# A change to a kernel

A Trainium2 kernel in Tile. Each change is traced through the code before it is run; then its result is given, and at the end why.

## The inputs

From the reference program:

~~~python
D_MODEL = 2048
BATCH = 1
SEQ = 256
DEPTH = 1
N_MEM = 256
RET_HEADS = 8
RET_QK_DIM = 128
RET_V_DIM = 256
D_RET_QK = RET_HEADS * RET_QK_DIM
D_RET_V = RET_HEADS * RET_V_DIM
RET_CHUNK = 128
RNN_WIDTH = D_MODEL
RNN_BLOCKS = 16
RNN_BLOCK = RNN_WIDTH // RNN_BLOCKS
RNN_CONV = 4
RG_C = 8.0
XA_HEADS = 4
XA_HEAD_DIM = D_MODEL // XA_HEADS
D_FF = 5632
FFN_CONV = 3
ROPE_BASE = 10000.0
NORM_EPS = 1e-6
GN_EPS = 1e-5
MAX_POS_OFFSET = 1024
kernel_name = "hybrid_retention_rglru_gated_merge"
~~~

The reference program's inputs, by name, type and shape:

~~~text
x: float32 [1, 256, 2048]
mem: float32 [1, 256, 2048]
positions: int32 [1, 256]
norm_mix_w: float32 [1, 2048]
w_in: float32 [1, 2048, 14336]
ret_gn_w: float32 [1, 2048]
rnn_conv_w: float32 [1, 4, 2048]
rnn_conv_b: float32 [1, 2048]
rg_w_a: float32 [1, 16, 128, 128]
rg_b_a: float32 [1, 2048]
rg_w_x: float32 [1, 16, 128, 128]
rg_b_x: float32 [1, 2048]
rg_lambda: float32 [1, 2048]
w_proj_ret: float32 [1, 2048, 2048]
w_proj_rnn: float32 [1, 2048, 2048]
w_mix_out: float32 [1, 2048, 2048]
norm_xa_w: float32 [1, 2048]
norm_mem_w: float32 [1, 2048]
xa_w_q: float32 [1, 2048, 2048]
xa_w_k: float32 [1, 2048, 2048]
xa_w_v: float32 [1, 2048, 2048]
xa_w_o: float32 [1, 2048, 2048]
norm_ffn_w: float32 [1, 2048]
ffn_w_up: float32 [1, 2048, 11264]
ffn_conv_w: float32 [1, 3, 11264]
ffn_conv_b: float32 [1, 11264]
ffn_w_down: float32 [1, 5632, 2048]
final_norm_w: float32 [2048]
~~~

## The kernel

This version passes the check below.

~~~python
from contextlib import ExitStack
import numpy as np
import concourse.bass as bass
import concourse.tile as tile
from concourse import mybir
from concourse._compat import with_exitstack
F32 = mybir.dt.float32
F32R = mybir.dt.float32r
I32 = mybir.dt.int32
AF = mybir.ActivationFunctionType
ALU = mybir.AluOpType
AX = mybir.AxisListType
P = 128
D = 2048
S = 256
NT = D // P
HEADS = 8
DK = 128
DV = 256
XH = 4
XD = D // XH
FF = 5632
NF = FF // P
BW = 512
KC = 4
KH = 2
RAW_BUFS = 3
PART_BUFS = 6
AHEAD = 2
WARM = 8
URGENT = 5
EPS = 1e-6
GN_EPS = 1e-5
FF_PARTS = [4, 4, 3]
O_Q, O_K, O_V, O_G = 0, 1024, 2048, 4096
O_XR, O_YR, O_GA, O_GB = 6144, 8192, 10240, 12288
C_ID, C_INVF, C_SIGN, C_DEC = 0, 128, 129, 130
C_WIDTH = 130 + HEADS * S
def constants():
    c = np.zeros((P, C_WIDTH), np.float32)
    c[:, C_ID : C_ID + P] = np.eye(P, dtype=np.float32)
    half = DK // 2
    inv = np.float32(10000.0) ** (
        -np.arange(half, dtype=np.float32) * np.float32(2.0) / np.float32(DK)
    )
    c[:, C_INVF] = np.concatenate([inv, inv])
    c[:, C_SIGN] = np.where(np.arange(P) < half, 1.0, -1.0)
    rel = np.arange(S, dtype=np.float64)[None, :] - np.arange(P, dtype=np.float64)[:, None]
    for h in range(HEADS):
        lg = np.log1p(-(2.0 ** (-5.0 - h)))
        dec = np.where(rel >= 0, np.exp(lg * np.maximum(rel, 0.0)), 0.0) * DK**-0.5
        c[:, C_DEC + h * S : C_DEC + (h + 1) * S] = dec
    return c
@with_exitstack
def hybrid_layer(
    ctx: ExitStack,
    tc: tile.TileContext,
    x: bass.AP,
    mem: bass.AP,
    positions: bass.AP,
    w_in: bass.AP,
    rg_w_a: bass.AP,
    rg_w_x: bass.AP,
    w_proj_ret: bass.AP,
    w_proj_rnn: bass.AP,
    w_mix_out: bass.AP,
    xa_w_q: bass.AP,
    xa_w_k: bass.AP,
    xa_w_v: bass.AP,
    xa_w_o: bass.AP,
    ffn_w_up: bass.AP,
    ffn_w_down: bass.AP,
    final_norm_w: bass.AP,
    consts: bass.AP,
    x_t: bass.AP,
    mem_t: bass.AP,
    by_feature: bass.AP,
    out: bass.AP,
):
    nc = tc.nc
    act, dve, pe, pool, sp = nc.scalar, nc.vector, nc.tensor, nc.gpsimd, nc.sync
    cp = ctx.enter_context(tc.tile_pool(name="cp", bufs=1))
    wp = ctx.enter_context(tc.tile_pool(name="wp", bufs=2))
    bp = ctx.enter_context(tc.tile_pool(name="bp", bufs=27))
    tp = ctx.enter_context(tc.tile_pool(name="tp", bufs=10))
    sp_ = ctx.enter_context(tc.tile_pool(name="sp", bufs=2))
    pm = ctx.enter_context(tc.tile_pool(name="pm", bufs=3, space=bass.MemoryType.PSUM))
    px = ctx.enter_context(tc.tile_pool(name="px", bufs=2, space=bass.MemoryType.PSUM))
    count = [0]
    def nm(s):
        count[0] += 1
        return f"{s}_{count[0]}"
    def big(shape, dt=F32, s="b"):
        return bp.tile(shape, dt, tag="big", name=nm(s))
    def tmp(s="t"):
        return tp.tile([P, 2, S], F32, tag="tmp", name=nm(s))
    def acc():
        return pm.tile([P, 2, BW], F32, tag="acc", name=nm("acc"))
    def small(shape=(P, 2, S)):
        return px.tile(list(shape), F32, tag="sm", name=nm("sm"))
    def load_rows(src, c, cs=slice(0, BW), t=None):
        if t is None:
            t = big([P, 2, BW], s="nat")
        rows = src[0].rearrange("(t p) d -> p t d", p=P)
        sp.dma_start(out=t[:, :, cs], in_=rows[:, :, c * BW + cs.start : c * BW + cs.stop])
        return t
    NF2 = 2 * NF
    pa = cp.tile([P, P], F32, name="pa")
    pb = cp.tile([P, 80], F32, name="pb")
    pf = cp.tile([P, 4, NF2], F32, name="pf")
    act.dma_start(out=pa, in_=by_feature[:, 0:P])
    cid = cp.tile([P, C_DEC], F32, name="cid")
    ident = cid[:, C_ID : C_ID + P]
    invf = cid[:, C_INVF : C_INVF + 1]
    sign = cid[:, C_SIGN : C_SIGN + 1]
    ones = cp.tile([P, P], F32, name="ones")
    dve.memset(ones, 1.0)
    mhalf = cp.tile([P, 8], F32, name="mhalf")
    dve.memset(mhalf, -0.5)
    early = sp_.tile([P, 1], F32, tag="pt3", bufs=2, name="early")
    act.activation(early, ones[:, 0:1], AF.Identity, scale=ones[:, 1:2])
    warm = px.tile([P, 2, S], F32, tag="sm", name="warm")
    for _ in range(WARM):
        pe.matmul(warm[:, 0, 0:P], ones, ones, start=True, stop=True)
    w0 = w_in[0]
    plan = []
    for g in range(2):
        for c in (O_Q, O_K):
            plan += [(w0, 0, NT, c + g * BW), (w0, 0, NT, O_V + g * 1024 + (c == O_K) * BW)]
        plan += [(w0, 0, NT, O_G + g * 1024 + b * BW) for b in range(2)]
    for b in range(4):
        plan += [(w0, 0, NT, c + b * BW) for c in (O_XR, O_YR)]
    for c, w in ((O_GB, w_proj_rnn[0]), (O_GA, w_proj_ret[0])):
        for b in range(4):
            plan += [(w0, 0, NT, c + b * BW), (w, 0, NT, b * BW)]
    plan += [(w_mix_out[0], 0, NT, b * BW) for b in range(4)]
    plan += [(w, 0, NT, b * BW) for b in range(4) for w in (xa_w_k[0], xa_w_q[0])]
    plan += [(w, 0, NT, b * BW) for w in (xa_w_v[0], xa_w_o[0]) for b in range(4)]
    b0 = 0
    for nb_ in FF_PARTS:
        for b in range(b0, b0 + nb_):
            plan += [(ffn_w_up[0], 0, NT, c + b * BW) for c in (0, FF)]
        plan += [(ffn_w_down[0], b0 * BW, 4 * nb_, b * BW) for b in range(4)]
        b0 += nb_
    stream = [(w, row + k * P, c) for w, row, nk, c in plan for k in range(0, nk, KC)]
    ahead, taken, gemms = [], [0], [0]
    xin = []
    def load_x(n):
        while len(xin) < n:
            t = big([P, 2, BW], s="nat")
            rows = x[0].rearrange("(t p) d -> p t d", p=P)
            c = len(xin) * BW
            act.dma_start(out=t, in_=rows[:, :, c : c + BW])
            xin.append(t)
    def prefetch(n):
        while len(ahead) < n and taken[0] < len(stream):
            w, row, c = stream[taken[0]]
            taken[0] += 1
            raw = wp.tile([P, KC, BW], F32, tag="raw", bufs=RAW_BUFS, name=nm("raw"))
            src = w[row : row + KC * P, c : c + BW].rearrange("(k p) n -> p k n", p=P)
            first = taken[0] == 1
            if taken[0] <= 4:
                xs.load(2 * taken[0] - 1)
            for a, b in ((0, 1), (1, 2), (2, 4)) if first else ((0, 2), (2, 4)) if taken[0] <= 3 else ((0, 4),):
                sp.dma_start(out=raw[:, a:b, :], in_=src[:, a:b, :])
                if a == 0 and taken[0] <= 4:
                    xs.load(2 * taken[0])
            if first:
                sp.dma_start(out=cid, in_=consts[:, 0:C_DEC])
                sp.dma_start(out=pb, in_=by_feature[:, P : P + 80])
                sp.dma_start(out=pf.rearrange("p a n -> p (a n)"), in_=by_feature[:, P + 80 :])
            parts = []
            for k in range(0, KC, KH):
                if taken[0] <= 4:
                    xs[2 * (taken[0] - 1) + k // KH]
                hi = wp.tile([P, KH, BW], F32R, tag="hi", bufs=PART_BUFS, name=nm("hi"))
                lo = wp.tile([P, KH, BW], F32R, tag="lo", bufs=PART_BUFS, name=nm("lo"))
                for cs in (slice(k, k + 1), slice(k + 1, k + 2)) if first and k == 0 else (slice(k, k + KH),):
                    ds = slice(cs.start - k, cs.stop - k)
                    if first and k == 0:
                        dve.tensor_copy(hi[:, ds], raw[:, cs, :])
                    else:
                        act.copy(hi[:, ds], raw[:, cs, :])
                    dve.tensor_tensor(
                        out=lo[:, ds], in0=raw[:, cs, :], in1=hi[:, ds].bitcast(F32), op=ALU.subtract
                    )
                parts.append((hi, lo))
            ahead.append(((row, c), parts))
            if taken[0] >= 4:
                load_x(min(4, 2 * (taken[0] - 3)))
    pending, step = [], [0]
    def later(n, fn):
        pending.append((step[0] + n + 1, fn))
    def chunks(nk, w, row, c):
        w_, row_, nk_, c_ = plan[gemms[0]]
        assert (row_, nk_, c_) == (row, nk, c) and w_.tensor is w.tensor, (gemms[0], row, nk, c)
        gemms[0] += 1
        for k in range(0, nk, KC):
            prefetch(1)
            (r_, c_), parts = ahead.pop(0)
            assert (r_, c_) == (row + k * P, c)
            prefetch(AHEAD)
            yield k, parts
            step[0] += 1
            due = [p for p in pending if p[0] <= step[0]]
            pending[:] = [p for p in pending if p[0] > step[0]]
            for _, fn in due:
                fn()
    def gemm_t(w, row, st, nk, col):
        accs = [acc(), acc()]
        first = gemms[0] == 0
        phase = 0
        for k0, parts in chunks(nk, w, row, col):
            last = k0 + KC >= nk
            for pr in range(2):
                if first and k0 == 0:
                    runs = [[(t, kk, j) for t in (0, 1)] for kk in range(KC) for j in range(2)]
                else:
                    if k0 == 0:
                        phase = 0
                    elif last:
                        phase = 1
                    runs = [[(t, kk, j) for j in range(2) for kk in range(KC)] for t in (phase, 1 - phase)]
                    phase = 1 - phase
                for t, kk, j in (r for run in runs for r in run):
                    k = k0 + kk
                    sx = st[k // 2][:, k % 2, :]
                    part = parts[kk // KH][t][:, kk % KH, (2 * pr + j) * P : (2 * pr + j + 1) * P]
                    a = accs[pr][:, j, :]
                    if t == 1:
                        a, sx = a[:, S:BW], sx[:, 0:S]
                    pe.matmul(
                        a, part, sx, start=k == 0 and t == 0, stop=k == nk - 1 and t == 0, skip_group_check=True
                    )
                if pr == 0 and not last:
                    st[(k0 + KC) // 2 + 1]
        return accs
    def products_n(o, sx, hi, lo, tt, start, stop):
        h = sx[:, tt * P : (tt + 1) * P]
        l = sx[:, S + tt * P : S + (tt + 1) * P]
        pe.matmul(o, h, hi, start=start, stop=False)
        pe.matmul(o, l, hi, start=False, stop=False)
        pe.matmul(o, h, lo, start=False, stop=stop)
    def gemm_n(w, row, st, nk, col):
        a = acc()
        for k0, parts in chunks(nk, w, row, col):
            for tt in range(2):
                for kk in range(KC):
                    k = k0 + kk
                    hi, lo = (t[:, kk % KH, :] for t in parts[kk // KH])
                    products_n(a[:, tt, :], st[k // 2][:, k % 2, :], hi, lo, tt, k == 0, k == nk - 1)
        return a
    def product(o, l, r, start, stop):
        for i, (a, b) in enumerate(((l[0], r[0]), (l[0], r[1]), (l[1], r[0]))):
            pe.matmul(o, a, b, start=start and i == 0, stop=stop and i == 2, skip_group_check=True)
    def halves(t, j, cs=slice(0, S)):
        return t[:, j, cs], t[:, j, S + cs.start : S + cs.stop]
    def transposed(rows):
        for k in range(0, rows.shape[2], 2 * P):
            t = small()
            for j in range(2):
                for tt in range(2):
                    pe.transpose(
                        t[:, j, tt * P : (tt + 1) * P], rows[:, tt, k + j * P : k + (j + 1) * P], ident
                    )
            yield t
    def joined(a, s="j"):
        c = tmp("c")
        o = tmp(s)
        with tc.high_priority(URGENT):
            act.copy(c, a[:, :, S:BW])
            dve.tensor_tensor(out=o, in0=a[:, :, 0:S], in1=c, op=ALU.add)
        return o
    def split_pair(src, scale=None):
        t = big([P, 2, BW], F32R, s="s")
        if scale is None:
            act.copy(t[:, :, 0:S], src)
            dve.tensor_tensor(out=t[:, :, S:BW], in0=src, in1=t[:, :, 0:S].bitcast(F32), op=ALU.subtract)
        else:
            act.mul(t[:, :, 0:S], src, scale)
            dve.scalar_tensor_tensor(
                out=t[:, :, S:BW], in0=src, scalar=scale, in1=t[:, :, 0:S].bitcast(F32),
                op0=ALU.mult, op1=ALU.subtract,
            )
        return t
    def split_rows(a, r):
        hi, lo = (big([P, 2, BW], F32R, s="v") for _ in range(2))
        for tt in range(2):
            c = r[:, tt : tt + 1]
            act.mul(hi[:, tt, :], a[:, tt, :], c)
            dve.scalar_tensor_tensor(
                out=lo[:, tt, :], in0=a[:, tt, :], scalar=c, in1=hi[:, tt, :].bitcast(F32),
                op0=ALU.mult, op1=ALU.subtract,
            )
        return hi, lo
    def split_cols(src, wcol):
        t = big([P, 2, BW], F32R, s="s")
        for j in range(2):
            act.activation(t[:, j, 0:S], src[:, j, :], AF.Identity, scale=wcol(j))
            dve.scalar_tensor_tensor(
                out=t[:, j, S:BW], in0=src[:, j, :], scalar=wcol(j), in1=t[:, j, 0:S].bitcast(F32),
                op0=ALU.mult, op1=ALU.subtract,
            )
        return t
    half_rs0 = cp.tile([P, 2], F32, name="half_rs0")
    def col(t, base):
        return lambda i: t[:, base + i : base + i + 1]
    p_mix, p_cb = col(pa, 0), col(pa, 80)
    def p_cw(i, t):
        return pa[:, 16 + i * 16 + t : 17 + i * 16 + t]
    p_xa, p_mem, p_ffn = (col(pb, b) for b in (32, 48, 64))
    def spread_tokens(r):
        diag = tmp("diag")
        bc = small((P, S))
        for tt in range(2):
            dve.tensor_scalar_mul(diag[:, 0, tt * P : (tt + 1) * P], ident, r[:, tt : tt + 1])
            pe.matmul(
                bc[:, tt * P : (tt + 1) * P], ones, diag[:, 0, tt * P : (tt + 1) * P], start=True, stop=True
            )
        act.copy(rsb, bc)
    def rsqrt_small(ap, n, scale, eps):
        v = sp_.tile([P, n], F32, tag="rv", bufs=4, name=nm("rv"))
        dve.tensor_scalar(out=v, in0=ap, scalar1=scale, scalar2=eps, op0=ALU.mult, op1=ALU.add)
        o = sp_.tile([P, n], F32, tag="ro", bufs=5, name=nm("ro"))
        pool.tensor_tensor(out=o, in0=v, in1=mhalf[:, 0:n], op=ALU.pow)
        return o
    class Pairs(list):
        def __init__(self, src, wcol):
            self.src, self.wcol, self.raw = src, wcol, []
        def load(self, n, eng=None):
            while len(self.raw) < n:
                k2 = len(self.raw)
                t = tmp("xt")
                (eng or sp).dma_start(out=t, in_=self.src[:, 2 * k2 : 2 * k2 + 2, :])
                self.raw.append(t)
        def __getitem__(self, i):
            while len(self) <= i:
                k2 = len(self)
                self.load(min(NT // 2, k2 + 3))
                self.append(split_cols(self.raw[k2], lambda j: self.wcol(2 * k2 + j)))
            return list.__getitem__(self, i)
    xs = Pairs(x_t, p_mix)
    qacc = gemm_t(w0, 0, xs, NT, O_Q)
    posi = big([P, S], I32, s="posi")
    sp.dma_start(out=posi, in_=positions[0].partition_broadcast(P))
    def rms(rows, pin=False):
        ss = sp_.tile([P, 2, 4], F32, tag="ss0", name=nm("ss"))
        for c in range(4):
            for tt in range(2):
                junk = tp.tile([P, BW], F32, tag="tmp", name=nm("junk"))
                i = act.activation(junk, rows[c][:, tt, :], AF.Square, accum_out=ss[:, tt, c : c + 1])
                if pin:
                    tc.keep_in_program_order(i)
        var = sp_.tile([P, 2], F32, tag="var", name=nm("var"))
        dve.tensor_reduce(out=var, in_=ss, axis=AX.X, op=ALU.add)
        return rsqrt_small(var, 2, 1.0 / D, EPS)
    rs0 = rms(xin, pin=True)
    dve.tensor_scalar_mul(half_rs0, rs0, 0.5)
    rsb = cp.tile([P, S], F32, name="rsb")
    spread_tokens(rs0)
    rsb2 = rsb[:, None, :].to_broadcast([P, 2, S])
    def scaled(a, s):
        z = joined(a, s)
        dve.tensor_tensor(out=z, in0=z, in1=rsb2, op=ALU.mult)
        return z
    half_gn = pb[:, 16:32]
    dve.tensor_scalar_mul(half_gn, half_gn, 0.5)
    TWO_PI = 2.0 * np.pi
    C1 = 6.28125
    C2 = float(np.float32(np.round((TWO_PI - C1) * 2.0**17) / 2.0**17))
    C3 = TWO_PI - C1 - C2
    MAGIC = 12582912.0
    cos = cp.tile([P, S], F32, name="cos")
    sin = cp.tile([P, S], F32, name="sin")
    ang, turns, red = (tmp("rot")[:, 0, :] for _ in range(3))
    dve.tensor_copy(ang, posi)
    dve.tensor_scalar_mul(ang, ang, invf)
    dve.tensor_scalar(out=turns, in0=ang, scalar1=1.0 / TWO_PI, scalar2=MAGIC, op0=ALU.mult, op1=ALU.add)
    dve.tensor_scalar_add(turns, turns, -MAGIC)
    dve.scalar_tensor_tensor(out=red, in0=turns, scalar=-C1, in1=ang, op0=ALU.mult, op1=ALU.add)
    dve.scalar_tensor_tensor(out=red, in0=turns, scalar=-C2, in1=red, op0=ALU.mult, op1=ALU.add)
    dve.scalar_tensor_tensor(out=red, in0=turns, scalar=-C3, in1=red, op0=ALU.mult, op1=ALU.add)
    dve.tensor_scalar(out=red, in0=red, scalar1=3.1415925, scalar2=-3.1415925, op0=ALU.min, op1=ALU.max)
    act.activation(sin, red, AF.Sin)
    dve.scalar_tensor_tensor(out=ang, in0=red, scalar=-1.0, in1=red, op0=ALU.mult, op1=ALU.max)
    dve.tensor_scalar(out=ang, in0=ang, scalar1=-1.0, scalar2=float(np.pi / 2), op0=ALU.mult, op1=ALU.add)
    act.activation(cos, ang, AF.Sin)
    dve.scalar_tensor_tensor(out=sin, in0=sin, scalar=sign, in1=rsb, op0=ALU.mult, op1=ALU.mult)
    dve.tensor_tensor(out=cos, in0=cos, in1=rsb, op=ALU.mult)
    def rotated(a):
        o = []
        cb = cos[:, None, :].to_broadcast([P, 2, S])
        for pr in range(2):
            q = joined(a[pr], "q")
            ta, tb = tmp("ta"), tmp("tb")
            dve.tensor_tensor(out=ta, in0=q, in1=cb, op=ALU.mult)
            for lo_, hi_ in ((0, 64), (64, 128)):
                dve.tensor_tensor(
                    out=tb[lo_:hi_], in0=q[64 - lo_ : 128 - lo_],
                    in1=sin[64 - lo_ : 128 - lo_, None, :].to_broadcast([64, 2, S]), op=ALU.mult,
                )
            dve.tensor_add(ta, ta, tb)
            o.append(split_pair(ta))
        return o
    ret = []
    def finish_head(g, hh, raw):
        for t in transposed(raw):
            ret.append(split_cols(t, lambda j: half_gn[:, g * 8 + hh * 2 + j : g * 8 + hh * 2 + j + 1]))
    def retain(g, qr, kr, vs, dec, gates):
        stats = sp_.tile([P, 8, 2], F32, tag="mv", name=nm("mv"))
        raws = []
        def scores(hh):
            sc = small((P, 384))
            k, q = kr[hh // 2], qr[hh // 2]
            product(sc[:, 0:S], halves(k, hh % 2, slice(0, P)), halves(q, hh % 2), True, True)
            late = slice(P, S)
            product(sc[:, S : S + P], halves(k, hh % 2, late), halves(q, hh % 2, late), True, True)
            pr_ = tp.tile([P, 384], F32, tag="pret", bufs=2, name=nm("pret"))
            dve.tensor_tensor(out=pr_[:, 0:S], in0=sc[:, 0:S], in1=dec[:, hh, :], op=ALU.mult)
            dve.tensor_tensor(out=pr_[:, S:384], in0=sc[:, S:384], in1=dec[:, hh, 0:P], op=ALU.mult)
            phi, plo = (tp.tile([P, 384], F32R, tag="tmp", name=nm("ps")) for _ in range(2))
            act.copy(phi, pr_)
            dve.tensor_tensor(out=plo, in0=pr_, in1=phi.bitcast(F32), op=ALU.subtract)
            later(0, lambda: values(hh, phi, plo))
        def values(hh, phi, plo):
            vc = slice((hh % 2) * DV, (hh % 2 + 1) * DV)
            v0, v1 = ([t[:, tt, vc] for t in vs[hh // 2]] for tt in range(2))
            p0, p1, p2 = ([t[:, c * P : (c + 1) * P] for t in (phi, plo)] for c in range(3))
            ro = small()
            product(ro[:, 0, :], p0, v0, True, True)
            product(ro[:, 1, :], p1, v0, True, False)
            product(ro[:, 1, :], p2, v1, False, True)
            bn = sp_.tile([P, 2, 6], F32, tag="bn", name=nm("bn"))
            rc = tmp("rc")
            act.copy(rc, ro)
            for tt in range(2):
                dve.bn_stats(out=bn[:, tt, :], in_=rc[:, tt, :])
                dve.bn_aggr(out=stats[:, 2 * hh + tt, :], in_=bn[:, tt, :])
            raws.append(rc)
            if hh == 3:
                normalise()
        def normalise():
            rstd = rsqrt_small(stats[:, :, 1], 8, 1.0, GN_EPS).rearrange("p (h t) -> p h t", t=2)
            for tt in range(2):
                dve.tensor_scalar_mul(rstd[:, :, tt], rstd[:, :, tt], rs0[:, tt : tt + 1])
            for hh in range(4):
                for tt in range(2):
                    y = raws[hh][:, tt, :]
                    dve.scalar_tensor_tensor(
                        out=y, in0=y, scalar=stats[:, 2 * hh + tt, 0:1],
                        in1=gates[hh // 2][:, tt, (hh % 2) * DV : (hh % 2 + 1) * DV],
                        op0=ALU.subtract, op1=ALU.mult,
                    )
                    act.mul(y, y, rstd[:, hh, tt : tt + 1])
                later(1 + hh // 2, lambda hh=hh: finish_head(g, hh, raws[hh]))
        for hh in range(4):
            later(hh, lambda hh=hh: scores(hh))
    for g in range(2):
        dec = big([P, 4, S], s="dec")
        vs, turned = [], []
        for b, o in enumerate((O_Q, O_K)):
            a = qacc if g == b == 0 else gemm_t(w0, 0, xs, NT, o + g * BW)
            if b == 0:
                sp.dma_start(
                    out=dec,
                    in_=consts[:, C_DEC + g * 4 * S : C_DEC + (g + 1) * 4 * S].rearrange("p (h s) -> p h s", s=S),
                )
            if g > 0:
                turned.append(rotated(a))
            v = gemm_n(w0, 0, xs, NT, O_V + g * 1024 + b * BW)
            if g == 0:
                turned.append(rotated(a))
            vs.append(split_rows(v, rs0))
        qr, kr = turned
        gates = []
        for b in range(2):
            a = gemm_n(w0, 0, xs, NT, O_G + g * 1024 + b * BW)
            t = big([P, 2, BW], s="gate")
            for tt in range(2):
                act.activation(t[:, tt, :], a[:, tt, :], AF.Tanh, scale=half_rs0[:, tt : tt + 1])
            dve.scalar_tensor_tensor(out=t, in0=t, scalar=1.0, in1=a, op0=ALU.add, op1=ALU.mult)
            gates.append(t)
        retain(g, qr, kr, vs, dec, gates)
    lam = pb[:, 0:16]
    def sm16(s):
        return cp.tile([P, 16], F32, name=s)
    lt = tmp("lt")
    l_abs, l_z, l_s, l_s2, l_p = (lt[:, 0, 16 * i : 16 * i + 16] for i in range(5))
    dve.scalar_tensor_tensor(out=l_abs, in0=lam, scalar=-1.0, in1=lam, op0=ALU.mult, op1=ALU.max)
    act.activation(l_z, l_abs, AF.Exp, scale=-1.0)
    dve.tensor_scalar_add(l_s, l_z, 2.0)
    dve.reciprocal(l_s, l_s)
    dve.tensor_mul(l_s, l_s, l_z)
    dve.tensor_mul(l_s2, l_s, l_s)
    dve.memset(l_p, 2.0 / 17.0)
    for i in range(7, -1, -1):
        dve.tensor_mul(l_p, l_p, l_s2)
        dve.tensor_scalar_add(l_p, l_p, 2.0 / (2 * i + 1))
    dve.tensor_mul(l_p, l_p, l_s)
    dve.tensor_scalar(out=l_z, in0=lam, scalar1=-1.0, scalar2=0.0, op0=ALU.mult, op1=ALU.max)
    dve.tensor_add(l_p, l_p, l_z)
    half_c, neg_half_c, half_ba, half_bx = (sm16(f"h{i}") for i in range(4))
    dve.tensor_scalar_mul(half_c, l_p, 4.0)
    dve.tensor_scalar_mul(neg_half_c, l_p, -4.0)
    dve.tensor_scalar_mul(half_ba, pa[:, 96:112], 0.5)
    dve.tensor_scalar_mul(half_bx, pa[:, 112:128], 0.5)
    K0 = float(np.sqrt(2.0 / np.pi))
    rnn = []
    def recur(b, rgw, xr, gl):
        aa, tt_, ti = big([P, 4, S], s="aa"), big([P, 4, S], s="tt"), big([P, 4, S], s="ti")
        for j in range(4):
            t = 4 * b + j
            c1 = slice(t, t + 1)
            gp = small()
            for i in range(2):
                pe.matmul(gp[:, i, :], rgw[:, i, j, :], xr[:, j, :], start=True, stop=True)
            tr = tp.tile([P, S], F32, tag="tr", bufs=2, name=nm("tr"))
            act.activation(tr, gp[:, 0, :], AF.Tanh, scale=0.5, bias=half_ba[:, c1])
            act.activation(ti[:, j, :], gp[:, 1, :], AF.Tanh, scale=0.5, bias=half_bx[:, c1])
            act.activation(aa[:, j, :], tr, AF.Exp, scale=neg_half_c[:, c1], bias=neg_half_c[:, c1])
            act.activation(tt_[:, j, :], tr, AF.Tanh, scale=half_c[:, c1], bias=half_c[:, c1])
        for pr in range(2):
            cs = slice(2 * pr, 2 * pr + 2)
            a2 = tmp("a2")
            dve.tensor_tensor(out=a2, in0=aa[:, cs, :], in1=aa[:, cs, :], op=ALU.mult)
            dve.scalar_tensor_tensor(
                out=tt_[:, cs, :], in0=a2, scalar=1.0, in1=tt_[:, cs, :], op0=ALU.add, op1=ALU.mult
            )
        act.activation(tt_, tt_, AF.Sqrt, scale=0.25)
        dve.scalar_tensor_tensor(out=ti, in0=ti, scalar=1.0, in1=xr, op0=ALU.add, op1=ALU.mult)
        dve.tensor_tensor(out=ti, in0=ti, in1=tt_, op=ALU.mult)
        for j in range(4):
            dve.tensor_tensor_scan(
                out=xr[:, j, :], data0=aa[:, j, :], data1=ti[:, j, :], initial=0.0, op0=ALU.mult, op1=ALU.add
            )
        for pr in range(2):
            o = tmp("rn")
            cs = slice(2 * pr, 2 * pr + 2)
            dve.tensor_tensor(out=o, in0=xr[:, cs, :], in1=gl[:, cs, :], op=ALU.mult)
            rnn.append(split_pair(o, 0.5))
    for b in range(4):
        rgw = big([P, 2, 4, P], s="rgw")
        for i, src in enumerate((rg_w_a, rg_w_x)):
            sp.dma_start(out=rgw[:, i], in_=src[0, 4 * b : 4 * b + 4].rearrange("g i j -> i g j"))
        xr = big([P, 4, S], s="xr")
        for pr, a in enumerate(gemm_t(w0, 0, xs, NT, O_XR + b * BW)):
            z = scaled(a, "xz")
            for j in range(2):
                t = 4 * b + 2 * pr + j
                y = xr[:, 2 * pr + j, :]
                act.activation(y, z[:, j, :], AF.Identity, scale=p_cw(3, t), bias=p_cb(t))
                for s in range(1, 4):
                    dve.scalar_tensor_tensor(
                        out=y[:, s:S], in0=z[:, j, 0 : S - s], scalar=p_cw(3 - s, t), in1=y[:, s:S],
                        op0=ALU.mult, op1=ALU.add,
                    )
        gl = big([P, 4, S], s="gl")
        for pr, a in enumerate(gemm_t(w0, 0, xs, NT, O_YR + b * BW)):
            y = scaled(a, "yz")
            y2, th = tmp("y2"), tmp("yt")
            act.activation(y2, y, AF.Square)
            dve.tensor_scalar(out=y2, in0=y2, scalar1=0.044715 * K0, scalar2=K0, op0=ALU.mult, op1=ALU.add)
            dve.tensor_tensor(out=y2, in0=y2, in1=y, op=ALU.mult)
            act.activation(th, y2, AF.Tanh)
            dve.scalar_tensor_tensor(
                out=gl[:, 2 * pr : 2 * pr + 2, :], in0=th, scalar=1.0, in1=y, op0=ALU.add, op1=ALU.mult
            )
        later(0, lambda a=(b, rgw, xr, gl): recur(*a))
    def gated(c0, w, st, b):
        sig = []
        for a in gemm_t(w0, 0, xs, NT, c0 + b * BW):
            z = scaled(a, "gz")
            t = tp.tile([P, 2, S], F32, tag="sig", bufs=4, name=nm("sig"))
            act.activation(t, z, AF.Tanh, scale=0.5)
            sig.append(t)
        res = []
        for pr, a in enumerate(gemm_t(w, 0, st, NT, b * BW)):
            z = joined(a, "pz")
            res.append((sig[pr], z))
        return res
    mb = []
    for b in range(4):
        o = big([P, 4, S], s="mb")
        for pr, (s_, z) in enumerate(gated(O_GB, w_proj_rnn[0], rnn, b)):
            dve.scalar_tensor_tensor(
                out=o[:, 2 * pr : 2 * pr + 2, :], in0=s_, scalar=1.0, in1=z, op0=ALU.add, op1=ALU.mult
            )
        mb.append(o)
    merged = []
    for b in range(4):
        for pr, (s_, z) in enumerate(gated(O_GA, w_proj_ret[0], ret, b)):
            m = tmp("m")
            dve.scalar_tensor_tensor(out=m, in0=s_, scalar=1.0, in1=z, op0=ALU.add, op1=ALU.mult)
            dve.tensor_add(m, m, mb[b][:, 2 * pr : 2 * pr + 2, :])
            merged.append(split_pair(m, 0.5))
    hrow = [load_rows(x, c) for c in range(4)]
    mnat = [load_rows(mem, c) for c in range(4)]
    ms = Pairs(mem_t, p_mem)
    def residual(w, st, out, wcol, steps=None):
        ss = sp_.tile([P, 2, 4], F32, tag="ss0", name=nm("ss"))
        for b in range(4):
            if steps:
                steps(b)
            h = hrow[b]
            dve.tensor_add(h, h, gemm_n(w, 0, st, NT, b * BW))
            squares(h, ss, b)
            for pr in range(2):
                later(pr, lambda b=b, pr=pr: turn(b, pr, out, wcol))
        return ss
    def turn(b, pr, out, wcol):
        for t in transposed(hrow[b][:, :, pr * S : (pr + 1) * S]):
            out.append(split_cols(t, lambda j: wcol(4 * b + 2 * pr + j)))
    def squares(y, ss, i):
        for tt in range(2):
            square(y[:, tt, :], ss[:, tt, i : i + 1])
    def square(y, o):
        junk = tp.tile([P, BW], F32, tag="tmp", name=nm("junk"))
        act.activation(junk[:, 0 : y.shape[1]], y, AF.Square, accum_out=o)
    def rstd_rows(ss):
        var = sp_.tile([P, 2], F32, tag="var", name=nm("var"))
        dve.tensor_reduce(out=var, in_=ss, axis=AX.X, op=ALU.add)
        return rsqrt_small(var, 2, 1.0 / D, EPS)
    rsms = []
    def memory_steps(b):
        if b == 1:
            rsms.append(rms(mnat))
            later(3, lambda: spread_tokens(rsms[0]))
        if b == 3:
            ms.load(2)
            later(0, lambda: ms[0])
            later(1, lambda: ms[1])
    h1s = []
    ss1 = residual(w_mix_out[0], merged, h1s, p_xa, memory_steps)
    lscale = sp_.tile([P, 2], F32, tag="ls", name="lscale")
    dve.tensor_scalar_mul(lscale, rstd_rows(ss1), float(XD**-0.5))
    pTs = []
    def softmax(q, k):
        lg = small()
        for tt in range(2):
            for i in range(4):
                product(
                    lg[:, tt, :], halves(q[i // 2], i % 2, slice(tt * P, (tt + 1) * P)),
                    halves(k[i // 2], i % 2), i == 0, i == 3,
                )
        mx, nb, sm, rsm = (sp_.tile([P, 2], F32, tag=f"sx{i}", name=nm("sx")) for i in range(4))
        dve.tensor_reduce(out=mx, in_=lg, axis=AX.X, op=ALU.max)
        dve.scalar_tensor_tensor(out=nb, in0=mx, scalar=-1.0, in1=lscale, op0=ALU.mult, op1=ALU.mult)
        pr_ = tmp("prob")
        for tt in range(2):
            c1 = slice(tt, tt + 1)
            act.activation(
                pr_[:, tt, :], lg[:, tt, :], AF.Exp, scale=lscale[:, c1], bias=nb[:, c1], accum_out=sm[:, c1]
            )
        dve.reciprocal(rsm, sm)
        for tt in range(2):
            dve.tensor_scalar_mul(pr_[:, tt, :], pr_[:, tt, :], rsm[:, tt : tt + 1])
        later(1, lambda: transpose_probs(pr_))
    def transpose_probs(pr_):
        t = small()
        for kt in range(2):
            for tt in range(2):
                pe.transpose(t[:, kt, tt * P : (tt + 1) * P], pr_[:, tt, kt * P : (kt + 1) * P], ident)
        pT = tp.tile([P, 2, S], F32, tag="sig", bufs=4, name=nm("pT"))
        act.copy(pT, t)
        pTs.append(pT)
    for b in range(XH):
        ks = []
        for a in gemm_t(xa_w_k[0], 0, ms, NT, b * BW):
            z = joined(a, "kz")
            dve.tensor_tensor(out=z, in0=z, in1=rsb2, op=ALU.mult)
            ks.append(split_pair(z))
        qs = [split_pair(joined(a, "qz")) for a in gemm_t(xa_w_q[0], 0, h1s, NT, b * BW)]
        later(0, lambda a=(qs, ks): softmax(*a))
    osp = []
    def attend(b, v):
        phi, plo = (tp.tile([P, 2, S], F32R, tag="tmp", name=nm("ps")) for _ in range(2))
        act.copy(phi, pTs[b])
        dve.tensor_tensor(out=plo, in0=pTs[b], in1=phi.bitcast(F32), op=ALU.subtract)
        for pr in range(2):
            o = small()
            for j in range(2):
                cs = slice((2 * pr + j) * P, (2 * pr + j + 1) * P)
                for kt in range(2):
                    product(
                        o[:, j, :], [t[:, kt, cs] for t in v], (phi[:, kt, :], plo[:, kt, :]), kt == 0, kt == 1
                    )
            oc = tmp("oc")
            act.copy(oc, o)
            osp.append(split_pair(oc))
    for b in range(XH):
        v = split_rows(gemm_n(xa_w_v[0], 0, ms, NT, b * BW), rsms[0])
        later(0, lambda b=b, v=v: attend(b, v))
    h2s = []
    ss2 = residual(xa_w_o[0], osp, h2s, p_ffn)
    rs2 = rstd_rows(ss2)
    later(1, lambda: spread_tokens(rs2))
    def conv_up(c0, b, dst):
        for pr, a in enumerate(gemm_t(ffn_w_up[0], 0, h2s, NT, c0 + b * BW)):
            z = scaled(a, "uz")
            for j in range(2):
                t = c0 // P + 4 * b + 2 * pr + j
                y = dst[:, 2 * pr + j, :]
                act.activation(y, z[:, j, :], AF.Identity, scale=pf[:, 2, t : t + 1], bias=pf[:, 3, t : t + 1])
                for s in range(1, 3):
                    dve.scalar_tensor_tensor(
                        out=y[:, s:S], in0=z[:, j, 0 : S - s], scalar=pf[:, 2 - s, t : t + 1], in1=y[:, s:S],
                        op0=ALU.mult, op1=ALU.add,
                    )
    def down(b0, hid, b, final):
        n = len(hid) * 2
        h = hrow[b]
        if not final or b < 3:
            a = gemm_n(ffn_w_down[0], b0 * BW, hid, n, b * BW)
            dve.tensor_add(h, h, a)
            if final:
                finish(b)
            return
        accs = [acc(), acc()]
        parts = [p for _, ps in chunks(n, ffn_w_down[0], b0 * BW, b * BW) for p in ps]
        for tt in range(2):
            for c in range(2):
                cs = slice(c * S, (c + 1) * S)
                for k in range(n):
                    hi, lo = (t[:, k % KH, cs] for t in parts[k // KH])
                    products_n(accs[c][:, tt, 0:S], hid[k // 2][:, k % 2, :], hi, lo, tt, k == 0, k == n - 1)
                dve.tensor_add(h[:, tt, cs], h[:, tt, cs], accs[c][:, tt, 0:S])
                square(h[:, tt, cs], ss3[:, tt, b + c : b + c + 1])
            part = sp_.tile([P, 1], F32, tag="pt3", bufs=2, name=nm("pt3"))
            dve.tensor_reduce(out=part, in_=ss3[:, tt, 0:4], axis=AX.X, op=ALU.add)
            dve.tensor_scalar(out=part, in0=part, scalar1=1.0 / D, scalar2=EPS, op0=ALU.mult, op1=ALU.add)
            r = rsqrt_small(ss3[:, tt, 4:5], 1, 1.0 / D, part)
            for c in (3, 0, 1, 2):
                y = hrow[c][:, tt, :]
                if c == 3:
                    dve.scalar_tensor_tensor(
                        out=y, in0=y, scalar=r, in1=wfin[1][:, 1, :], op0=ALU.mult, op1=ALU.mult
                    )
                elif c == 1:
                    dve.tensor_scalar_mul(y, y, r)
                else:
                    act.mul(y, y, r)
                sp.dma_start(out=out[0, tt * P : (tt + 1) * P, c * BW : (c + 1) * BW], in_=y)
    ss3 = sp_.tile([P, 2, 5], F32, tag="ss3", bufs=1, name="ss3")
    def finish(b):
        for tt in range(2):
            y = hrow[b][:, tt, :]
            square(y, ss3[:, tt, b : b + 1])
            dve.tensor_tensor(out=y, in0=y, in1=wfin[b // 2][:, b % 2, :], op=ALU.mult)
    b0 = 0
    for part, nb_ in enumerate(FF_PARTS):
        final = part == len(FF_PARTS) - 1
        hid = []
        for b in range(b0, b0 + nb_):
            gt, vl = big([P, 4, S], s="fg"), big([P, 4, S], s="fv")
            conv_up(0, b, gt)
            conv_up(FF, b, vl)
            for pr in range(2):
                cs = slice(2 * pr, 2 * pr + 2)
                th, o = tmp("ft"), tmp("fo")
                act.activation(th, gt[:, cs, :], AF.Tanh, scale=0.5)
                dve.scalar_tensor_tensor(out=o, in0=th, scalar=1.0, in1=gt[:, cs, :], op0=ALU.add, op1=ALU.mult)
                dve.tensor_tensor(out=o, in0=o, in1=vl[:, cs, :], op=ALU.mult)
                hid.append(split_pair(o, 0.5))
        if final:
            wfin = []
            for i in range(2):
                t = big([P, 2, BW], s="wf")
                sp.dma_start(
                    out=t.rearrange("p a n -> p (a n)"),
                    in_=final_norm_w[i * 1024 : (i + 1) * 1024].partition_broadcast(P),
                )
                wfin.append(t)
        for b in range(4):
            down(b0, hid, b, final)
        b0 += nb_
_INS = [
    "x", "mem", "positions", "w_in", "rg_w_a", "rg_w_x", "w_proj_ret", "w_proj_rnn", "w_mix_out",
    "xa_w_q", "xa_w_k", "xa_w_v", "xa_w_o", "ffn_w_up", "ffn_w_down", "final_norm_w",
]
_BY_FEATURE = [
    "norm_mix_w", "rnn_conv_w", "rnn_conv_b", "rg_b_a", "rg_b_x",
    "rg_lambda", "ret_gn_w", "norm_xa_w", "norm_mem_w", "norm_ffn_w", "ffn_conv_w", "ffn_conv_b",
]
def kernel(**inputs):
    import concourse.bacc as bacc
    from concourse.bass_utils import run_bass_kernel_spmd
    nc = bacc.Bacc("TRN2", target_bir_lowering=False, num_devices=1, dynamic_dma_scratch_size=1024)
    arrays, args = {}, []
    given = {name: np.ascontiguousarray(inputs[name]) for name in _INS}
    given["consts"] = constants()
    for name in ("x", "mem"):
        by_feature = given[name][0].T.reshape(NT, P, S)
        given[name + "_t"] = np.ascontiguousarray(by_feature.transpose(1, 0, 2))
    columns = [np.asarray(inputs[name]).reshape(-1, P).T for name in _BY_FEATURE]
    given["by_feature"] = np.ascontiguousarray(np.concatenate(columns, axis=1))
    for name, a in given.items():
        arrays[f"in_{name}"] = a
        args.append(
            nc.dram_tensor(f"in_{name}", a.shape, mybir.dt.from_np(a.dtype), kind="ExternalInput").ap()
        )
    args.append(nc.dram_tensor("out_0", (1, S, D), F32, kind="ExternalOutput").ap())
    with tile.TileContext(nc) as tc:
        hybrid_layer(tc, *args)
    res = run_bass_kernel_spmd(nc, [arrays], core_ids=[0])
    return res.results[0]["out_0"]
~~~

## The check

Each version is built for the chip and then run in the instruction-level simulator with its race detector on. The run must end, and the outputs must be finite and agree with the reference within bounds. A version can fail by a data race, a semaphore race, a deadlock, NaN or inf, wrong values, a read of memory that it has not written, or a refusal by the build. The simulator fills memory that was never written with NaN and refuses most reads of bytes that still belong to an earlier tile. Tile gives a tile its slot at its first write; tiles of one tag take their slots in the order in which the code first writes them, while other ready work may be reordered; a deadlock over slots is found when the kernel is built. The race detector takes semaphore waits and drains, with what follows from them, as order. Queue order serves between TensorE's matmuls and transposes, except in the row-tile case below; on another engine it does not order a compute instruction's write after an earlier compute instruction's read, whatever the distance. It also counts as data races, when nothing orders them, two engines on one PSUM bank and 32-partition quadrant, reads included; two matmuls from different row tiles of one tiling mode into one bank and quadrant; and two Pool instructions in which different Q7 cores both read or both write the same 16 partitions, the cores being counted from each operand's start partition. A wait on an engine's compute instruction covers its earlier compute instructions. Most reads of SBUF or PSUM bytes last written under another tensor's name are refused, padding included.

## Change 1, to the kernel above

~~~diff
--- before.py
+++ after.py
@@ -108,7 +108,7 @@
     pa = cp.tile([P, P], F32, name="pa")
     pb = cp.tile([P, 80], F32, name="pb")
     pf = cp.tile([P, 4, NF2], F32, name="pf")
-    act.dma_start(out=pa, in_=by_feature[:, 0:P])
+    act.dma_start(out=pa[:, 0:16], in_=by_feature[:, 0:16])
     cid = cp.tile([P, C_DEC], F32, name="cid")
     ident = cid[:, C_ID : C_ID + P]
     invf = cid[:, C_INVF : C_INVF + 1]
@@ -166,6 +166,7 @@
                 if a == 0 and taken[0] <= 4:
                     xs.load(2 * taken[0])
             if first:
+                sp.dma_start(out=pa[:, 16:P], in_=by_feature[:, 16:P])
                 sp.dma_start(out=cid, in_=consts[:, 0:C_DEC])
                 sp.dma_start(out=pb, in_=by_feature[:, P : P + 80])
                 sp.dma_start(out=pf.rearrange("p a n -> p (a n)"), in_=by_feature[:, P + 80 :])
@@ -212,17 +213,17 @@
         phase = 0
         for k0, parts in chunks(nk, w, row, col):
             last = k0 + KC >= nk
-            for pr in range(2):
-                if first and k0 == 0:
-                    runs = [[(t, kk, j) for t in (0, 1)] for kk in range(KC) for j in range(2)]
-                else:
-                    if k0 == 0:
-                        phase = 0
-                    elif last:
-                        phase = 1
-                    runs = [[(t, kk, j) for j in range(2) for kk in range(KC)] for t in (phase, 1 - phase)]
-                    phase = 1 - phase
-                for t, kk, j in (r for run in runs for r in run):
+            tiles = [(kk, j) for j in range(2) for kk in range(KC)]
+            if first and k0 == 0:
+                runs = [[(t, pr, kk, j) for t in (0, 1)] for pr in range(2) for kk in range(KC) for j in range(2)]
+            elif k0 == 0 or last:
+                runs = [[(t, pr, kk, j) for kk, j in tiles] for pr in range(2) for t in (pr, 1 - pr)]
+                phase = 0
+            else:
+                runs = [[(t, pr, kk, j) for pr in range(2) for kk, j in tiles] for t in (phase, 1 - phase)]
+                phase = 1 - phase
+            for i, run in enumerate(runs):
+                for t, pr, kk, j in run:
                     k = k0 + kk
                     sx = st[k // 2][:, k % 2, :]
                     part = parts[kk // KH][t][:, kk % KH, (2 * pr + j) * P : (2 * pr + j + 1) * P]
@@ -232,7 +233,7 @@
                     pe.matmul(
                         a, part, sx, start=k == 0 and t == 0, stop=k == nk - 1 and t == 0, skip_group_check=True
                     )
-                if pr == 0 and not last:
+                if i + 1 == len(runs) // 2 and not last:
                     st[(k0 + KC) // 2 + 1]
         return accs
     def products_n(o, sx, hi, lo, tt, start, stop):
@@ -327,11 +328,16 @@
     class Pairs(list):
         def __init__(self, src, wcol):
             self.src, self.wcol, self.raw = src, wcol, []
-        def load(self, n, eng=None):
+        def load(self, n):
             while len(self.raw) < n:
                 k2 = len(self.raw)
                 t = tmp("xt")
-                (eng or sp).dma_start(out=t, in_=self.src[:, 2 * k2 : 2 * k2 + 2, :])
+                src = self.src[:, 2 * k2 : 2 * k2 + 2, :]
+                if k2 == 0 and self is xs:
+                    sp.dma_start(out=t[:, 0, :], in_=src[:, 0, :])
+                    act.dma_start(out=t[:, 1, :], in_=src[:, 1, :])
+                else:
+                    sp.dma_start(out=t, in_=src)
                 self.raw.append(t)
         def __getitem__(self, i):
             while len(self) <= i:
@@ -357,7 +363,6 @@
     rs0 = rms(xin, pin=True)
     dve.tensor_scalar_mul(half_rs0, rs0, 0.5)
     rsb = cp.tile([P, S], F32, name="rsb")
-    spread_tokens(rs0)
     rsb2 = rsb[:, None, :].to_broadcast([P, 2, S])
     def scaled(a, s):
         z = joined(a, s)
@@ -365,28 +370,31 @@
         return z
     half_gn = pb[:, 16:32]
     dve.tensor_scalar_mul(half_gn, half_gn, 0.5)
+    cos = cp.tile([P, S], F32, name="cos")
+    sin = cp.tile([P, S], F32, name="sin")
     TWO_PI = 2.0 * np.pi
     C1 = 6.28125
     C2 = float(np.float32(np.round((TWO_PI - C1) * 2.0**17) / 2.0**17))
     C3 = TWO_PI - C1 - C2
     MAGIC = 12582912.0
-    cos = cp.tile([P, S], F32, name="cos")
-    sin = cp.tile([P, S], F32, name="sin")
-    ang, turns, red = (tmp("rot")[:, 0, :] for _ in range(3))
-    dve.tensor_copy(ang, posi)
-    dve.tensor_scalar_mul(ang, ang, invf)
-    dve.tensor_scalar(out=turns, in0=ang, scalar1=1.0 / TWO_PI, scalar2=MAGIC, op0=ALU.mult, op1=ALU.add)
-    dve.tensor_scalar_add(turns, turns, -MAGIC)
-    dve.scalar_tensor_tensor(out=red, in0=turns, scalar=-C1, in1=ang, op0=ALU.mult, op1=ALU.add)
-    dve.scalar_tensor_tensor(out=red, in0=turns, scalar=-C2, in1=red, op0=ALU.mult, op1=ALU.add)
-    dve.scalar_tensor_tensor(out=red, in0=turns, scalar=-C3, in1=red, op0=ALU.mult, op1=ALU.add)
-    dve.tensor_scalar(out=red, in0=red, scalar1=3.1415925, scalar2=-3.1415925, op0=ALU.min, op1=ALU.max)
-    act.activation(sin, red, AF.Sin)
-    dve.scalar_tensor_tensor(out=ang, in0=red, scalar=-1.0, in1=red, op0=ALU.mult, op1=ALU.max)
-    dve.tensor_scalar(out=ang, in0=ang, scalar1=-1.0, scalar2=float(np.pi / 2), op0=ALU.mult, op1=ALU.add)
-    act.activation(cos, ang, AF.Sin)
-    dve.scalar_tensor_tensor(out=sin, in0=sin, scalar=sign, in1=rsb, op0=ALU.mult, op1=ALU.mult)
-    dve.tensor_tensor(out=cos, in0=cos, in1=rsb, op=ALU.mult)
+    def tables():
+        spread_tokens(rs0)
+        ang, turns, red = (tmp("rot")[:, 0, :] for _ in range(3))
+        dve.tensor_copy(ang, posi)
+        dve.tensor_scalar_mul(ang, ang, invf)
+        dve.tensor_scalar(out=turns, in0=ang, scalar1=1.0 / TWO_PI, scalar2=MAGIC, op0=ALU.mult, op1=ALU.add)
+        dve.tensor_scalar_add(turns, turns, -MAGIC)
+        dve.scalar_tensor_tensor(out=red, in0=turns, scalar=-C1, in1=ang, op0=ALU.mult, op1=ALU.add)
+        dve.scalar_tensor_tensor(out=red, in0=turns, scalar=-C2, in1=red, op0=ALU.mult, op1=ALU.add)
+        dve.scalar_tensor_tensor(out=red, in0=turns, scalar=-C3, in1=red, op0=ALU.mult, op1=ALU.add)
+        dve.tensor_scalar(out=red, in0=red, scalar1=3.1415925, scalar2=-3.1415925, op0=ALU.min, op1=ALU.max)
+        act.activation(sin, red, AF.Sin)
+        dve.scalar_tensor_tensor(out=ang, in0=red, scalar=-1.0, in1=red, op0=ALU.mult, op1=ALU.max)
+        dve.tensor_scalar(out=ang, in0=ang, scalar1=-1.0, scalar2=float(np.pi / 2), op0=ALU.mult, op1=ALU.add)
+        act.activation(cos, ang, AF.Sin)
+        dve.scalar_tensor_tensor(out=sin, in0=sin, scalar=sign, in1=rsb, op0=ALU.mult, op1=ALU.mult)
+        dve.tensor_tensor(out=cos, in0=cos, in1=rsb, op=ALU.mult)
+    later(1, tables)
     def rotated(a):
         o = []
         cb = cos[:, None, :].to_broadcast([P, 2, S])
@@ -566,33 +574,24 @@
                 out=gl[:, 2 * pr : 2 * pr + 2, :], in0=th, scalar=1.0, in1=y, op0=ALU.add, op1=ALU.mult
             )
         later(0, lambda a=(b, rgw, xr, gl): recur(*a))
-    def gated(c0, w, st, b):
-        sig = []
-        for a in gemm_t(w0, 0, xs, NT, c0 + b * BW):
-            z = scaled(a, "gz")
-            t = tp.tile([P, 2, S], F32, tag="sig", bufs=4, name=nm("sig"))
-            act.activation(t, z, AF.Tanh, scale=0.5)
-            sig.append(t)
-        res = []
-        for pr, a in enumerate(gemm_t(w, 0, st, NT, b * BW)):
-            z = joined(a, "pz")
-            res.append((sig[pr], z))
-        return res
-    mb = []
+    def gated(c0, w, st, b, o):
+        a = gemm_n(w0, 0, xs, NT, c0 + b * BW)
+        t = tp.tile([P, 2, BW], F32, tag="sig", bufs=2, name=nm("sig"))
+        for tt in range(2):
+            act.activation(t[:, tt, :], a[:, tt, :], AF.Tanh, scale=half_rs0[:, tt : tt + 1])
+        z = gemm_n(w, 0, st, NT, b * BW)
+        dve.scalar_tensor_tensor(out=o, in0=t, scalar=1.0, in1=z, op0=ALU.add, op1=ALU.mult)
+        return o
+    merged = []
+    def turn_merged(m, pr):
+        for t in transposed(m[:, :, pr * S : (pr + 1) * S]):
+            merged.append(split_pair(t, 0.5))
+    mb = [gated(O_GB, w_proj_rnn[0], rnn, b, big([P, 2, BW], s="mb")) for b in range(4)]
     for b in range(4):
-        o = big([P, 4, S], s="mb")
-        for pr, (s_, z) in enumerate(gated(O_GB, w_proj_rnn[0], rnn, b)):
-            dve.scalar_tensor_tensor(
-                out=o[:, 2 * pr : 2 * pr + 2, :], in0=s_, scalar=1.0, in1=z, op0=ALU.add, op1=ALU.mult
-            )
-        mb.append(o)
-    merged = []
-    for b in range(4):
-        for pr, (s_, z) in enumerate(gated(O_GA, w_proj_ret[0], ret, b)):
-            m = tmp("m")
-            dve.scalar_tensor_tensor(out=m, in0=s_, scalar=1.0, in1=z, op0=ALU.add, op1=ALU.mult)
-            dve.tensor_add(m, m, mb[b][:, 2 * pr : 2 * pr + 2, :])
-            merged.append(split_pair(m, 0.5))
+        m = gated(O_GA, w_proj_ret[0], ret, b, big([P, 2, BW], s="m"))
+        dve.tensor_add(m, m, mb[b])
+        for pr in range(2):
+            later(pr, lambda m=m, pr=pr: turn_merged(m, pr))
     hrow = [load_rows(x, c) for c in range(4)]
     mnat = [load_rows(mem, c) for c in range(4)]
     ms = Pairs(mem_t, p_mem)
@@ -633,7 +632,7 @@
     ss1 = residual(w_mix_out[0], merged, h1s, p_xa, memory_steps)
     lscale = sp_.tile([P, 2], F32, tag="ls", name="lscale")
     dve.tensor_scalar_mul(lscale, rstd_rows(ss1), float(XD**-0.5))
-    pTs = []
+    pTs, done = [], [0]
     def softmax(q, k):
         lg = small()
         for tt in range(2):
@@ -660,9 +659,12 @@
         for kt in range(2):
             for tt in range(2):
                 pe.transpose(t[:, kt, tt * P : (tt + 1) * P], pr_[:, tt, kt * P : (kt + 1) * P], ident)
-        pT = tp.tile([P, 2, S], F32, tag="sig", bufs=4, name=nm("pT"))
+        if done[0] == len(pTs):
+            two = tp.tile([P, 2, BW], F32, tag="sig", bufs=2, name=nm("pT"))
+            pTs.extend(two[:, i, :].rearrange("p (k s) -> p k s", s=S) for i in range(2))
+        pT = pTs[done[0]]
+        done[0] += 1
         act.copy(pT, t)
-        pTs.append(pT)
     for b in range(XH):
         ks = []
         for a in gemm_t(xa_w_k[0], 0, ms, NT, b * BW):
@@ -723,8 +725,13 @@
                 for k in range(n):
                     hi, lo = (t[:, k % KH, cs] for t in parts[k // KH])
                     products_n(accs[c][:, tt, 0:S], hid[k // 2][:, k % 2, :], hi, lo, tt, k == 0, k == n - 1)
-                dve.tensor_add(h[:, tt, cs], h[:, tt, cs], accs[c][:, tt, 0:S])
-                square(h[:, tt, cs], ss3[:, tt, b + c : b + c + 1])
+                y = h[:, tt, cs]
+                dve.tensor_add(y, y, accs[c][:, tt, 0:S])
+                junk = tp.tile([P, S], F32, tag="tr", bufs=2, name=nm("junk"))
+                dve.scalar_tensor_tensor(
+                    out=junk, in0=y, scalar=1.0, in1=y, op0=ALU.mult, op1=ALU.mult,
+                    accum_out=ss3[:, tt, b + c : b + c + 1],
+                )
             part = sp_.tile([P, 1], F32, tag="pt3", bufs=2, name=nm("pt3"))
             dve.tensor_reduce(out=part, in_=ss3[:, tt, 0:4], axis=AX.X, op=ALU.add)
             dve.tensor_scalar(out=part, in0=part, scalar1=1.0 / D, scalar2=EPS, op0=ALU.mult, op1=ALU.add)
@@ -739,7 +746,8 @@
                     dve.tensor_scalar_mul(y, y, r)
                 else:
                     act.mul(y, y, r)
-                sp.dma_start(out=out[0, tt * P : (tt + 1) * P, c * BW : (c + 1) * BW], in_=y)
+                queue = act if c == 2 else sp
+                queue.dma_start(out=out[0, tt * P : (tt + 1) * P, c * BW : (c + 1) * BW], in_=y)
     ss3 = sp_.tile([P, 2, 5], F32, tag="ss3", bufs=1, name="ss3")
     def finish(b):
         for tt in range(2):
~~~

### Trace

1. Hunks in order.
 - `pa` is loaded by two DMAs, columns 0:16 on `act` and 16:128 on `sp`, the second issued inside the first `prefetch`.
 - `gemm_t`: the loop over `pr` moves into `runs`; order of (t, pr, kk, j) changes; the prefetched `st[...]` touch moves to the middle run.
 - `Pairs.load`: `eng` goes; pair 0 of `xs` is loaded by two DMAs.
 - `spread_tokens(rs0)` and the rotary tables move into `tables`, run by `later(1, tables)`.
 - `gated` becomes row-major through `gemm_n`; tag `sig` becomes 2 x [P,2,BW]; `turn_merged` transposes through `small()`.
 - `pTs` become halves of shared `sig` tiles.
 - `down`: square on `dve` with `accum_out`, junk in tag `tr`.
 - Output column block 2 leaves on `act`'s queue.

2. `pa`. Does anything read columns 16:128 before the second DMA? `p_mix` reads 0:16 only; `p_cw`, `p_cb`, `half_ba` and `half_bx` read 16:128, all written in the code after the first `gemm_t`, while the `sp` DMA is issued in the first `prefetch`. Tile orders readers after it. Closed.

3. `Pairs.load`. `self is xs` runs only after `xs` is bound, since `prefetch` is first called from `gemm_t`. Halves [:,0,:] and [:,1,:] cover the [P,2,S] tile. `ms.load(2)` passes no `eng`. Closed.

4. `gemm_t`, first call, k0 = 0: each run is t = 0 then t = 1 for one (pr, kk, j). For kk = 0, t = 0 has `start=True` and clears the bank before t = 1 adds to columns 256:512. This is sound. Eight runs per `pr`, 16 in all; the touch comes after i = 7, the end of pr = 0, as before.

5. Middle chunk, k0 = 4: `runs` has two entries, t = phase for both `pr`, then 1 - phase. No start applies (k is at least 4), so order only reorders sums. Last chunk: `stop` on k = 15, t = 0 may precede t = 1 matmuls for pr = 0; the Trainium skill states that `last_mm` behaves as flag 0, so the additions still land. Closed there.

6. Any later `gemm_t`, k0 = 0: the list is `for pr in range(2) for t in (pr, 1 - pr)`. Run by hand: pr 0 gives t = 0, 1; pr 1 gives t = 1, 0. The old code reset `phase = 0` for each `pr` at k0 = 0, so both began with t = 0. Does the new order for pr 1 meet the start flag properly? The flag is unchanged: `start=k == 0 and t == 0`. So for pr 1 the eight t = 1 matmuls (j 0 and 1, kk 0 to 3) go first with start False into `a[:, S:BW]` of `accs[1]`, and only then does t = 0, k = 0 start.

7. What do those eight matmuls meet? `acc()` is [P,2,512] fp32, two banks, tag `acc` with 3 slots. First trips: `qacc` takes two tiles, the V `gemm_n` one, and the K `gemm_t` (g = 0, b = 1) two more, so its tiles reuse slots released by earlier accumulators. The earlier matmuls wrote all 512 columns of each bank, so the written-bits of columns 256:512 are set. The Trainium skill's PSUM page states that a matmul without `first_mm` accumulates where the bit is set. The first access of the new tile's columns 256:512 is therefore a read-and-add of bytes last written under an earlier tile's name. Nothing between writes them under the new name: `acc()` only names the tile, and ScalarE or VectorE only read the earlier one.

8. What if that read were tolerated? Then t = 0, k = 0, j starts: it clears the zero region, the whole bank, and overwrites 512 columns. The low-weight products of kk 0 to 3 are lost, and the remaining t = 0 matmuls accumulate. Half the output features (pr 1) of that GEMM lack 4 of 16 low-part products. That is a finite error of low-part size. The same happens in every later `gemm_t`: K, the second Q and K, XR, YR, the cross-attention k and q, and every up projection. The read comes first.

9. `tables`. `later(1, tables)` is registered at step 4, due at step 6, which falls within the four V chunks (steps 5 to 8). `rotated(a)` for g = 0 is written after V, so `cos`, `sin` and `rsb` are written before their first read. `tmp` slots: all eight `xt` tiles are split by the end of the first GEMM. Closed by the step count.

10. `gated`. `gemm_n` gives rows of tokens, so the per-token `half_rs0[:, tt]` as scale replaces the `rsb2` product and the 0.5; z is unscaled as before. `sig` bytes: 2 x 4 KiB against 4 x 2 KiB, the same. For slots of `big`: xs 8, ret 8, rnn 8 and three `mb` make 27, and `mb[3]` is first written after the last rnn product releases tiles. The count fits exactly.

11. `merged`. For b = 3 the two `turn_merged` calls fall due after chunks 0 and 1 of the first mix GEMM, appending entries 6 and 7; chunk 3 (k = 12 to 15) is the first to read `st[6]`. Order of appends follows b, pr. Closed.

12. `pTs` and `down`. `done[0] == len(pTs)` at 0 and 2 allocates a tile; each half is written by `act.copy` before `attend` reads it. `junk` [P,S] matches tag `tr`'s shape, and `ss3[:, tt, 3:5]` is written before its reduction and the `rsqrt_small` read. The changed output queue reads `y` after `act.mul`, ordered by Tile.

13. Weighing. The finding of steps 6 and 7 holds on every schedule, because the list is fixed and these matmuls, into one bank of one tile, keep their order in TensorE's queue. Its first effect is an accumulating read of a slot's older contents in `accs[1]` of the K projection; the lost low products come later and would show only as a finite deviation. The forecast is a refused read of another tile's bytes, with wrong values as the second possibility if the simulator lets the accumulation through.

Verdict before the run: it reads memory that it has not written, or goes out of bounds (chance of passing: 6 in 100).

### Result

The version read memory that it had not written, or went out of bounds.

~~~text
RuntimeError: Attempt to read data for psum tensor acc_106_588 (id: 7) accessed memory that's potentially conflicting with
  - acc_2_98 (line 98, id: 3)
~~~

## Trying a fix

Steps 6 and 7 found it. `acc_106_588` (id 7) is likely K's `accs[1]`; `acc_2_98` (line 98, id 3) is the second tile of `qacc`, the slot's earlier owner. The repair puts `t` = 0 first at `k0 == 0`; the last chunk should again end on its stop.

~~~diff
--- before.py
+++ after.py
@@ -218,5 +218,5 @@
                 runs = [[(t, pr, kk, j) for t in (0, 1)] for pr in range(2) for kk in range(KC) for j in range(2)]
             elif k0 == 0 or last:
-                runs = [[(t, pr, kk, j) for kk, j in tiles] for pr in range(2) for t in (pr, 1 - pr)]
+                runs = [[(t, pr, kk, j) for kk, j in tiles] for pr in range(2) for t in ((1, 0) if last else (0, 1))]
                 phase = 0
             else:
~~~

Every bank of a later `gemm_t` now meets its start matmul, which writes all 512 columns, before any low product is added; on the last chunk the stop matmul is again each bank's final one. Four runs remain, so the `st` touch keeps its place, and no tile is added. What can remain is a fault hidden behind this one, in the 27 `big` slots or the row-major `gated`; the counts recounted there fit, so a pass is likely. Chance of passing: 85 in 100.

The patched version passed the check.

The pass confirms that with t = 0 put first, the refused read is gone, and that every other hunk passes together with it; no hunk was tested alone, and the patched version was not run on a chip. The patch cures the fault. It gives up the order `(pr, 1 - pr)`, which began with a different `t` for each `pr` in the first and last chunks. The last chunk's change for `pr` 0 was not needed for this fault.

## Why change 1 failed

The deciding rule, from the Trainium skill's PSUM page, is that a matmul without `first_mm` adds where the written-bit is set, so a bank whose written-bits are set over older data has to meet a start before any matmul of the group without one. The old kernel was protected by `phase = 0` for each `pr` at `k0 == 0`.

By the same page a chip would be harmed too: the late start overwrites the bank and loses the `lo` products of four of sixteen k tiles in half the features. The size of that error was not measured.

The trace in hindsight. The forecast before the run was right. Steps 6 and 7 decided it: step 6 ran the run list for `pr` 1 by hand, and step 7 counted the three slots to the K projection. The result settles the doubt left open in step 8, whether the simulator tolerates the read: it does not. The lost low products of step 8 were never reached in the failing run. The patched version keeps every other hunk, and its pass agrees with the closings of steps 2 to 4 and 9 to 12 under the check. It does not test the early stop of step 5, because its last chunk takes t = 1 first for both `pr`.

To carry over. When matmuls of an accumulation group are reordered, list each PSUM bank's first matmul and check that it carries the start flag, unless the region was set to zero and no matmul there carries the flag. One without it adds to whatever the bank holds wherever the written-bits are set, which can be so on a slot's first use too, and a start that comes after it overwrites what it added on the columns that the start writes.
